# A change to a kernel

A Trainium2 kernel in raw Bass. Each change is traced through the code before it is run; then its result is given, and at the end why.

## The inputs

From the reference program:

~~~python
D_MODEL = 1024
BATCH = 1
SEQ = 1024
DEPTH = 1
CHUNK = 64
Q_BLOCK = 2 * CHUNK
D_MIX = D_MODEL
ATTN_HEADS = 8
HEAD_DIM = 64
D_ATTN = ATTN_HEADS * HEAD_DIM
D_CONV = D_MIX - D_ATTN
CONV_WIDTH = 3
N_EXPERTS = 32
TOP_K = 4
D_EXPERT = D_MODEL
SWIGLU_LIMIT = 7.0
SWIGLU_ALPHA = 1.702
MOE_BLOCK = 128
N_MOD = 6
EPS = 1e-6
SPLITS = (D_ATTN, 2 * D_ATTN, 3 * D_ATTN, 3 * D_ATTN + ATTN_HEADS,
          3 * D_ATTN + ATTN_HEADS + D_CONV, 3 * D_ATTN + ATTN_HEADS + 2 * D_CONV)
D_IN_PROJ = 3 * D_ATTN + ATTN_HEADS + 3 * D_CONV
kernel_name = "hybrid_fox_shortconv_moe_adaln"
_drawn_inputs = setup_inputs
def setup_inputs(seed: int = 0) -> dict:
    key = jax.random.key(seed)
    ks = jax.random.split(key, 20)
    L, D = DEPTH, D_MODEL
    nrm = jax.random.normal
    return {
        "x": nrm(ks[0], (BATCH, SEQ, D), jnp.float32),
        "c": nrm(ks[1], (BATCH, D), jnp.float32),
        "w_ada": nrm(ks[2], (L, D, N_MOD * D), jnp.float32) * (0.5 * D ** -0.5),
        "b_ada": nrm(ks[3], (L, N_MOD * D), jnp.float32) * 0.01,
        "norm1_w": 1.0 + 0.1 * nrm(ks[4], (L, D), jnp.float32),
        "w_in": nrm(ks[5], (L, D, D_IN_PROJ), jnp.float32) * D ** -0.5,
        "b_forget": 3.0 + 0.5 * nrm(ks[6], (L, ATTN_HEADS), jnp.float32),
        "q_norm_w": 1.0 + 0.1 * nrm(ks[7], (L, HEAD_DIM), jnp.float32),
        "k_norm_w": 1.0 + 0.1 * nrm(ks[8], (L, HEAD_DIM), jnp.float32),
        "conv_w": nrm(ks[9], (L, CONV_WIDTH, D_CONV), jnp.float32) * CONV_WIDTH ** -0.5,
        "attn_out_norm_w": 1.0 + 0.1 * nrm(ks[10], (L, D_ATTN), jnp.float32),
        "conv_out_norm_w": 1.0 + 0.1 * nrm(ks[11], (L, D_CONV), jnp.float32),
        "w_out": nrm(ks[12], (L, D_MIX, D), jnp.float32) * D_MIX ** -0.5,
        "norm2_w": 1.0 + 0.1 * nrm(ks[13], (L, D), jnp.float32),
        "w_router": nrm(ks[14], (L, D, N_EXPERTS), jnp.float32) * D ** -0.5,
        "b_router": nrm(ks[15], (L, N_EXPERTS), jnp.float32) * 0.01,
        "w_gate_up": nrm(ks[16], (L, N_EXPERTS, D, 2 * D_EXPERT), jnp.float32) * D ** -0.5,
        "b_gate_up": nrm(ks[17], (L, N_EXPERTS, 2 * D_EXPERT), jnp.float32) * 0.01,
        "w_down": nrm(ks[18], (L, N_EXPERTS, D_EXPERT, D), jnp.float32) * D_EXPERT ** -0.5,
        "b_down": nrm(ks[19], (L, N_EXPERTS, D), jnp.float32) * 0.01,
    }
def setup_inputs(seed=0):
    import zlib
    import numpy as np
    out = dict(_drawn_inputs(seed))
    spreads = {}
    factors = {'b_ada': 3.027,
     'q_norm_w': 3.563,
     'k_norm_w': 3.945,
     'b_router': 6.101,
     'b_gate_up': 29.273,
     'b_down': 35.677}
    for name, (base, spread) in spreads.items():
        noise = np.random.default_rng([zlib.crc32(name.encode()), seed]).standard_normal(out[name].shape)
        drawn = base * np.exp(spread * noise) if base else spread * noise
        out[name] = __import__('jax').numpy.asarray(drawn.astype(out[name].dtype))
    for name, factor in factors.items():
        out[name] = (out[name] * factor).astype(out[name].dtype)
    return out
~~~

## The kernel

This version passes the check below. Parts that the changes do not touch are left out, as marked.

~~~python
import math
from contextlib import ExitStack
import concourse.bass as bass
from concourse import mybir
ALU = mybir.AluOpType
ACT = mybir.ActivationFunctionType
AX_X = mybir.AxisListType.X
F32 = mybir.dt.float32
F32R = mybir.dt.float32r
BF16 = mybir.dt.bfloat16
I32 = mybir.dt.int32
U32 = mybir.dt.uint32
P = 128
EPS = 1e-6
NEG = -(2.0 ** 100)
class Chain:
    def __init__(self, eng, sem, start=0):
        self.eng, self.sem, self.start, self.n = eng, sem, start, 0
    def link(self, ins):
        ins.then_inc(self.sem, 1)
        self.n += 1
        self.eng.wait_ge(self.sem, self.start + self.n)
class Shared:
    def semaphores(self, nc):
        self.held = []
        def sem(name):
            self.held.append(nc.alloc_semaphore(name=name))
            return self.held[-1]
# ... lines 29 to 32 left out
    def release(self, nc):
        nc.clear_and_free_semaphores(self.held)
        nc.all_engine_barrier()
def shared(nc, ctx, a):
    s = Shared()
    s.T, s.D = a["x"].shape[1], a["x"].shape[2]
    s.NT, s.KT = s.T // P, s.D // P
    s.H, s.HD = a["b_forget"].shape[1], a["q_norm_w"].shape[1]
    s.DA, s.DC = s.H * s.HD, a["conv_w"].shape[2]
    s.CT = s.DC // P
    s.E, s.TOPK = a["w_gate_up"].shape[1], 4
    s.GB = 256
    s.HALF = 512
    assert s.T == s.D == 1024 and s.DA == s.DC == 512 and s.HD == 64 and s.E == 32
    def sb(name, shape, dt, stack=ctx):
        return stack.enter_context(nc.sbuf_tensor(name, shape, dt))
    s.sb = sb
    dram = lambda name, shape, dt: nc.dram_tensor(name, shape, dt).ap()
    s.q_d = dram("q_d", [2, s.DA, s.T], F32)
    s.k_d = dram("k_d", [2, s.DA, s.T], F32)
    s.v_d = dram("v_d", [s.T, s.H, 2, s.HD], F32)
    s.extq_d = dram("extq_d", [s.H, 4, s.T], F32)
    s.extk_d = dram("extk_d", [s.H, 4, s.T], F32)
# ... lines 56 to 59 left out
    s.ident = sb("ident", [P, P], F32)
# ... lines 61 to 67 left out
    s.mask = sb("mask", [P, P], F32R)
    s.ident_r = sb("ident_r", [P, P], F32R)
    s.psum = ctx.enter_context(nc.psum_tensor("psum", [P, 8, 512], F32))
    return s
def project_block(nc, s, a):
    T, D, NT, KT, CT, H, HD, HALF = s.T, s.D, s.NT, s.KT, s.CT, s.H, s.HD, s.HALF
    SW = 256
    PIECE = 2
    NP = KT // PIECE
    psum = s.psum
    DA, DC = s.DA, s.DC
# ... lines 79 to 81 left out
    slabs = []
    for base, kind in ((0, "q"), (DA, "k")):
# ... lines 84 to 86 left out
    for j in range(DC // SW):
        for off, kind in ((DC, "gc"), (2 * DC, "u"), (0, "gb")):
            slabs += [(kind, g0 + off + j * SW, SW, j * SW // P)]
    units = []
    for j, (kind, col, w, t0) in enumerate(slabs):
        if kind == "v":
            units += [(j, kind, 0, i, t0) for i in range(NT)]
        else:
            units += [(j, kind, ct, h, t0 + ct) for ct in range(w // P) for h in range(T // HALF)]
    last_unit = {j: n for n, (j, *_) in enumerate(units)}
# ... lines 97 to 100 left out
    with ExitStack() as ctx:
        def sb(name, shape, dt, stack=ctx):
# ... lines 103 to 116 stand in the diff
        vst = [sb(f"a_vst{i}", [P, SW // HD, 2, HD], F32R) for i in range(2)]
        cT, ce = sb("a_cT", [P, KT], F32), sb("a_ce", [P, 2 * KT], F32)
        n1w = sb("a_n1w", [P, KT], F32)
        brow = s.convn[0:1, 2:4, :].rearrange("p a n -> p (a n)")
        mod_row = [sb(f"a_modrow{i}", [1, SW], F32) for i in range(2)]
        shift1, gain1 = sb("a_shift1", [P, KT], F32), sb("a_gain1", [P, KT], F32)
# ... lines 123 to 129 stand in the diff
        nolist = sb("a_nolist", [P, s.E * T // P, 3], I32)
        with ExitStack() as early:
            xin = sb("a_xin", [P, NT, D], F32, early)
        ucv = [sb(f"a_ucv{i}", [P, T + 2], F32) for i in range(2)]
        fz, fa, fe = (sb(f"a_f{i}", [H, HALF], F32) for i in "zae")
        cum = sb("a_cum", [H, T], F32)
        chi, clo = sb("a_chi", [H, T], F32R), sb("a_clo", [H, T], F32R)
        pone, mone = sb("a_pone", [H, T], F32), sb("a_mone", [H, T], F32)
# ... lines 138 to 146 left out
        unit_mm, ev_act, ev_dve = sem("a_unit_mm"), sem("a_ev_act"), sem("a_ev_dve")
        sq_ok, ms_mm, rstd_ok, qn_ok = sem("a_sq_ok"), sem("a_ms_mm"), sem("a_rstd_ok"), sem("a_qn_ok")
        qhi_ok, qlo_ok, vhi_ok = sem("a_qhi_ok"), sem("a_qlo_ok"), sem("a_vhi_ok")
        q_st = [sem(f"a_q_st{i}") for i in range(2)]
        v_st = [sem(f"a_v_st{i}") for i in range(2)]
        fz_ok, fe_ok, fl_ok, ext_ok, ext_st = sem("a_fz_ok"), sem("a_fe_ok"), sem("a_fl_ok"), sem("a_ext_ok"), sem("a_ext_st")
        ylast, csq_ok, cms_mm = sem("a_ylast"), sem("a_csq_ok"), sem("a_cms_mm")
# ... lines 154 to 159 stand in the diff
        def store_q(eng, k):
            j, kind, _, h, tile = units[qk_units[k]]
            dst = s.q_d if kind == "q" else s.k_d
            at = (slice(tile * P, (tile + 1) * P), slice(h * HALF, (h + 1) * HALF))
            eng.wait_ge(qhi_ok, k + 1)
            eng.dma_start(dst[0][at], qhi[k % 2][:, :].bitcast(F32)).then_inc(q_st[k % 2], 16)
            if k >= 2:
                eng.wait_ge(q_st[k % 2], 32 * (k // 2) + 0)
# ... lines 168 to 170 left out
            eng.dma_start(dst[1][at], qlo[k % 2][:, :].bitcast(F32)).then_inc(q_st[k % 2], 16)
        def conv_square(eng, y):
            eng.wait_ge(csq_ok, y + 1)
            nc.tensor.matmul(psum[:, 6 + y % 2, :], chanmean[:, :], sq[y % 2][:, :], start=(y < 2),
                             stop=(y >= 2 * CT - 2), skip_group_check=True).then_inc(cms_mm, 1)
# ... lines 176 to 182 left out
        with nc.Block() as block:
            @block.sync
            def _(sp):
                sp.dma_start(cT[:, :], a["c"].rearrange("a (k p) -> p (a k)", p=P)).then_inc(c_in, 16)
                for r in range(NADA):
                    if r >= 2:
                        sp.wait_ge(ada_mm, r - 1)
                    sp.dma_start(raw[r % 2][:, :, :],
                                 a["w_ada"][0].rearrange("(k p) n -> p k n", p=P)[:, :, r * SW:(r + 1) * SW]
                                 ).then_inc(ada_in[r % 2], 16)
                for j, (_, col, w, _) in enumerate(slabs):
                    if j < 2:
                        sp.wait_ge(ada_mm, NADA - 1 + j)
                    else:
                        sp.wait_ge(wlo_ok, NP * (j - 1))
# ... lines 198 to 203 stand in the diff
                own.link(nc.gpsimd.memset(s.ident[:, :], 0.0))
                own.link(nc.gpsimd.affine_select(out=s.ident[:, :], in_=s.ident[:, :], compare_op=ALU.not_equal,
                                                 fill=1.0, base=0, pattern=[[-1, P]], channel_multiplier=1))
                own.link(nc.gpsimd.memset(headmean[:, :], 0.0))
                for h in range(2):
                    own.link(nc.gpsimd.memset(headmean[64 * h:64 * h + 64, 64 * h:64 * h + 64], 1.0 / s.HD))
                own.link(nc.gpsimd.memset(chanmean[:, :], 1.0 / DC))
                own.link(nc.gpsimd.memset(nolist[:, :, :], 0))
                for c, base in ((1, T), (2, s.TOPK * T)):
                    own.link(nc.gpsimd.iota(nolist[:, :, c:c + 1].rearrange("p (a n) c -> p a (n c)", n=P),
                                            pattern=[[0, s.E * T // P // P], [1, P]], base=base,
                                            channel_multiplier=0))
                own.link(nc.gpsimd.memset(s.ones_row[:, :], 1.0))
                own.link(nc.gpsimd.memset(s.ones_all[:, :], 1.0))
# ... lines 218 to 223 stand in the diff
                    pool.wait_ge(ev_act, evacuated(n)[1])
                    nc.gpsimd.tensor_tensor(sq[k % 2][:, :], qraw[k % 2][:, :], qraw[k % 2][:, :],
                                            ALU.mult).then_inc(sq_ok, 1)
                    if k >= 2:
                        store_q(pool, k - 2)
                store_q(pool, NQK - 2)
                store_q(pool, NQK - 1)
                for m, n in enumerate(v_units):
                    j, _, _, i, t0 = units[n]
                    pool.wait_ge(ev_dve, evacuated(n)[1])
                    g = SW // HD
                    pool.dma_start(s.v_d[i * P:(i + 1) * P, t0 * g:(t0 + 1) * g, :, :], vst[m % 2][:, :, :, :].bitcast(F32)
# ... lines 236 to 243 left out
                for r, (qs, ks) in enumerate(((chi, mone), (clo, mone), (pone, chi), (pone, clo))):
                    for dst, src in ((s.extq_d, qs), (s.extk_d, ks)):
                        v = src[:, :].bitcast(F32) if src in (chi, clo) else src[:, :]
# ... lines 247 to 252 stand in the diff
                    nc.gpsimd.tensor_tensor(sq[k % 2][:, :], s.convn[:, ct, h * HALF:(h + 1) * HALF],
                                            s.convn[:, ct, h * HALF:(h + 1) * HALF], ALU.mult).then_inc(csq_ok, 1)
                pool.wait_ge(ext_st, 16 * 8)
                pool.wait_ge(nolist_st, 16)
                for i in range(2):
                    pool.wait_ge(q_st[i], 16 * NQK)
                    pool.wait_ge(v_st[i], 16 * NV // 2)
            @block.scalar
            def _(act):
# ... lines 262 to 272 left out
                for dst, src in loads:
                    act.dma_start(dst, src).then_inc(small_in, 16)
# ... lines 275 to 287 left out
                def split_hi(j):
                    w = slabs[j][2]
                    act.wait_ge(slab_in[j % 2], 16 * (j // 2 + 1))
                    if j >= 2:
                        act.wait_ge(unit_mm, last_unit[j - 2] + 1)
# ... lines 293 to 303 left out
                def root(k, bank):
                    if k >= 2:
                        act.wait_ge(qn_ok, k - 1)
                    nc.scalar.activation(rstd[k % 2][:, :], psum[:, bank + k % 2, :], ACT.Sqrt,
                                         bias=s.eps[:, :]).then_inc(rstd_ok, 1)
                def q_hi(k):
                    act.wait_ge(qn_ok, k + 1)
                    if k >= 2:
                        act.wait_ge(q_st[k % 2], 32 * (k // 2))
                    nc.scalar.activation(qhi[k % 2][:, :], stage[k % 2][:, :], ACT.Copy).then_inc(qhi_ok, 1)
                k = m = 0
                for n, (j, kind, ct, h, tile) in enumerate(units):
                    if n and units[n - 1][0] != j and 1 <= j < len(slabs) - 1:
                        split_hi(j + 1)
                    act.wait_ge(unit_mm, n + 1) if kind in ON_ACT or kind in "vf" else None
                    src = psum[:, n % 4, :]
                    if kind in "qk":
                        if k >= 2:
                            act.wait_ge(qn_ok, k - 1)
                        nc.scalar.activation(qraw[k % 2][:, :], src, ACT.Copy).then_inc(ev_act, 1)
# ... lines 324 to 344 left out
                for h in range(2):
                    act.wait_ge(cms_mm, 2 * CT - 1 + h)
                    root(NQK + h, 6)
            @block.vector
            def _(dve):
# ... lines 350 to 353 left out
                nc.vector.tensor_tensor(s.csilu[:, :], cT[:, :], ce[:, 0:KT], ALU.mult).then_inc(csilu_ok, 1)
                def xn(i):
# ... lines 356 to 358 left out
                    nc.vector.tensor_scalar(xin[:, i, :], xin[:, i, :], rs[:, NT + i:NT + i + 1], None,
                                            ALU.mult).then_inc(xnorm, 1)
# ... lines 361 to 363 left out
                for r in range(NADA):
# ... lines 365 to 367 left out
                    nc.vector.tensor_tensor(mod_row[r % 2][:, :], psum[0:1, r % 4, 0:SW],
                                            brow[:, r * SW:(r + 1) * SW], ALU.add).then_inc(modrow_ok, 1)
# ... lines 370 to 372 left out
                nc.vector.scalar_tensor_tensor(gain1[:, :], psum[:, 4, KT:2 * KT], 1.0, n1w[:, :],
                                               ALU.add, ALU.mult).then_inc(mod_ok, 1)
                dve.wait_ge(mod_ok, 2)
                def split_lo(j):
                    w = slabs[j][2]
                    for q in range(NP):
                        dve.wait_ge(whi_ok, NP * j + q + 1)
                        part = slice(PIECE * q, PIECE * (q + 1))
                        nc.vector.tensor_tensor(wlo[j % 2][:, part, 0:w], raw[j % 2][:, part, 0:w],
                                                whi[j % 2][:, part, 0:w].bitcast(F32), ALU.subtract).then_inc(wlo_ok, 1)
# ... lines 383 to 388 left out
                for u in range(2):
                    for kt in range(KT):
# ... lines 391 to 394 left out
                        nc.vector.tensor_scalar(h32[n % 2][:, :], psum[:, 5 + n % 3, :], gain1[:, kt:kt + 1],
                                                shift1[:, kt:kt + 1], ALU.mult, ALU.add).then_inc(h32_ok, 1)
# ... lines 397 to 400 left out
                def norm_qk(k):
                    kind = units[qk_units[k]][1]
                    dve.wait_ge(rstd_ok, k + 1)
# ... lines 404 to 407 left out
                    nc.vector.scalar_tensor_tensor(stage[k % 2][:, :], qraw[k % 2][:, :], qkw[:, w:w + 1],
                                                   rstd[k % 2][:, :], ALU.mult, ALU.mult).then_inc(qn_ok, 1)
                k = m = 0
                for n, (j, kind, ct, h, tile) in enumerate(units):
# ... lines 412 to 417 left out
                    src = psum[:, n % 4, :]
                    part = slice(h * HALF, (h + 1) * HALF)
# ... lines 420 to 424 left out
                    elif kind == "f":
                        dve.wait_ge(unit_mm, n + 1)
                        if h:
                            dve.wait_ge(fl_ok, 1)
                        nc.vector.tensor_scalar(fz[:, :], src[0:H, :], bf[:, 0:1], None, ALU.add).then_inc(fz_ok, 1)
# ... lines 430 to 446 left out
                    elif kind == "u":
                        dve.wait_ge(unit_mm, n + 1)
                        own.link(nc.vector.tensor_tensor(ucv[tile % 2][:, 2 + h * HALF:2 + (h + 1) * HALF], src,
                                                         s.convn[:, tile, part], ALU.mult))
                        dve.sem_inc(ev_dve, 1)
                        if h:
                            uc = ucv[tile % 2]
                            own.link(nc.vector.tensor_scalar(s.convn[:, tile, :], uc[:, 0:T], cvw[:, 0, tile:tile + 1],
                                                             None, ALU.mult))
                            for tap in (1, 2):
                                own.link(nc.vector.scalar_tensor_tensor(s.convn[:, tile, :], uc[:, tap:tap + T],
                                                                        cvw[:, tap, tile:tile + 1], s.convn[:, tile, :],
                                                                        ALU.mult, ALU.add))
                    elif kind == "gb":
                        dve.wait_ge(unit_mm, n + 1)
# ... lines 462 to 475 stand in the diff
                pe.wait_ge(consts, 1)
                for r in range(NADA):
# ... lines 478 to 480 left out
                    for k in range(KT):
                        mm = nc.tensor.matmul(psum[0:1, r % 4, 0:SW], s.csilu[:, k:k + 1], raw[r % 2][:, k, :],
# ... lines 483 to 499 left out
                for n, (j, kind, ct, h, tile) in enumerate(units):
# ... lines 501 to 514 left out
                    mm.then_inc(unit_mm, 1)
                    if n and units[n - 1][1] in "qk":
                        pe.wait_ge(sq_ok, k + 1)
                        if k >= 2:
                            pe.wait_ge(rstd_ok, k - 1)
# ... lines 520 to 527 left out
def attention_block(nc, s, a):
    T, D, NT, KT, H, HD = s.T, s.D, s.NT, s.KT, s.H, s.HD
# ... lines 530 to 547 left out
        for at, i in ((0, 6), (1, 7), (4, 8), (5, 9), (6, 10), (7, 11), (9, 12), (11, 13)):
            if NT * h + i < BLOCKS:
                scored[per_head * h + at].append(NT * h + i)
    early = range(6)
# ... lines 552 to 565 left out
    at_ring = {x: r for r, x in enumerate(ring)}
    with ExitStack() as ctx:
# ... lines 568 to 591 stand in the diff
        def probs(n):
            h, i = n // NT, n % NT
            return pr_short[:, i, :] if i < QB else pr_long[h % 2][:, i - QB, :]
        def scores_bank(n):
            L = (n % NT + 1) * P
            return psum[:, 2 * (n % 2):2 * (n % 2) + 2, :].rearrange("p b n -> p (b n)")[:, 0:L]
# ... lines 598 to 604 stand in the diff
                    sp.dma_start(q1[i][0:HD, :].bitcast(F32), s.q_d[0, rows, :]).then_inc(qk_in[i], 16)
# ... lines 606 to 621 stand in the diff
                sp.wait_ge(slab_in, 16)
# ... lines 623 to 632 stand in the diff
                    k, at = r % KT, 2 * D + r // KT * PW
                    pool.dma_start(wp[r % 2][:, :], a["w_ada"][0, k * P:(k + 1) * P, at:at + PW]).then_inc(wp_in[r % 2], 16)
# ... lines 635 to 637 left out
                for r in range(NPIECE):
                    cols = slice(r // KT * PW, (r // KT + 1) * PW)
                    pool.wait_ge(wp_in[r % 2], 16 * (r // 2 + 1))
                    k = r % KT
                    own.link(nc.gpsimd.tensor_tensor(wp[r % 2][:, :], wp[r % 2][:, :],
                                                     s.csilu[:, k:k + 1].broadcast_to([P, PW]), ALU.mult))
                    own.link(nc.gpsimd.tensor_tensor(s.modacc[:, cols], s.modacc[:, cols], wp[r % 2][:, :], ALU.add))
# ... lines 645 to 647 left out
            def _(act):
# ... lines 649 to 675 left out
                for n in scored[NCH - 1]:
                    exp(n)
# ... lines 678 to 691 stand in the diff
                def finish(u):
                    h, i0 = u // 2, QB * (u % 2)
                    n0 = NT * h + i0
                    dve.wait_ge(fold_mm, u + 1)
                    nc.vector.reciprocal(rl[:, n0:n0 + QB], rsum[:, n0:n0 + QB]).then_inc(rl_ok, 1)
                    dve.wait_ge(rl_ok, u + 1)
                    bank = TB + at_ring["out", u] % 3
                    nc.vector.tensor_tensor(s.attn[:, i0:i0 + QB, h * HD:(h + 1) * HD],
                                            psum[:, bank, 0:QB * HD].rearrange("p (a n) -> p a n", n=HD),
                                            rl[:, n0:n0 + QB].rearrange("p (a n) -> p a n", n=1)
                                            .broadcast_to([P, QB, HD]), ALU.mult).then_inc(o_ok, 1)
                for n in early:
                    lowest(n)
                for c in range(NCH):
# ... lines 706 to 708 left out
                                            pthi[c % R][:, 0:w].bitcast(F32), ALU.subtract).then_inc(ptlo_ok, 1)
                    if finished(c) is not None:
# ... lines 711 to 716 stand in the diff
                def ring_free(r):
                    if r < 0:
                        return
                    kind, x = ring[r]
                    pe.wait_ge(ptlo_ok if kind == "chunk" else o_ok, x + 1)
                def scores(n):
# ... lines 723 to 730 stand in the diff
                    for c0 in range(0, L, 512):
                        w = min(512, L - c0)
                        to = psum[:, 2 * (n % 2) + c0 // 512, 0:w]
                        diag = c0 + w == L
                        rows = slice(i * P, (i + 1) * P)
                        nc.tensor.matmul(to, q1[g][:, rows], k1[g][:, c0:c0 + w], start=True, stop=False)
                        mm = nc.tensor.matmul(to, q2[g][:, rows], k2[g][:, c0:c0 + w], start=False, stop=not diag)
                        if diag:
                            mm = nc.tensor.matmul(to[:, w - P:w], s.ident_r[:, :], s.mask[:, :],
# ... lines 740 to 751 left out
                def values(c):
# ... lines 753 to 755 left out
                    if kt == 0:
                        if u % 2 == 0:
                            pe.wait_ge(v_in[g], 16 * (h // 2 + 1))
# ... lines 759 to 762 left out
                    for part in (pthi, ptlo):
                        mm = nc.tensor.matmul(psum[:, OB, at:QB * P], vhl[g][:, kt, :], part[c % R][:, 0:QB * P - at],
                                              start=(kt == 0 and part is pthi), stop=(last and part is ptlo),
                                              skip_group_check=True)
                    mm.then_inc(pv_mm, 1)
                def fold_out(u):
                    r = at_ring["out", u]
                    ring_free(r - 3)
# ... lines 771 to 779 stand in the diff
                    turn(c)
                    if finished(c) is not None:
# ... lines 782 to 789 left out
def mixer_block(nc, s, a):
    T, D, NT, KT, CT, E, K4 = s.T, s.D, s.NT, s.KT, s.CT, s.E, s.TOPK
    psum = s.psum
    SL = 512
    NS = D // SL
    PIECE = 2
    NP = KT // PIECE
    with ExitStack() as ctx:
        def sb(name, shape, dt):
            return ctx.enter_context(nc.sbuf_tensor(name, shape, dt))
        sem = s.semaphores(nc)
        wraw = s.slab
        whi = [sb(f"c_whi{i}", [P, KT, SL], F32R) for i in range(NS)]
        wlo = [sb(f"c_wlo{i}", [P, KT, SL], F32R) for i in range(NS)]
        gate1 = sb("c_gate1", [P, D], F32)
        awbc = sb("c_awbc", [P, s.DA], F32)
        n2bc = sb("c_n2bc", [P, D], F32)
        gain2, shift2 = sb("c_gain2", [P, D], F32), sb("c_shift2", [P, D], F32)
# ... lines 808 to 818 stand in the diff
        st = [sb(f"c_st{i}", [P, 8], F32) for i in range(2)]
        lg = sb("c_lg", [P, E], F32)
# ... lines 821 to 826 left out
        tri, ones_bf = sb("c_tri", [P, P], BF16), sb("c_ones_bf", [P, P], BF16)
        iota_e = sb("c_iota_e", [P, E], F32)
# ... lines 829 to 835 stand in the diff
        consts, pool_own = sem("c_consts"), sem("c_pool_own")
        bc_mm, bc_ok, gain_ok = sem("c_bc_mm"), sem("c_bc_ok"), sem("c_gain_ok")
# ... lines 838 to 860 left out
        with nc.Block() as block:
            @block.sync
            def _(sp):
                for dst, src in ((n2bc[:, :], a["norm2_w"].broadcast_to([P, D])),
# ... lines 865 to 867 left out
                    sp.dma_start(dst, src).then_inc(small_in, 16)
# ... lines 869 to 872 left out
                def step(t, b):
# ... lines 874 to 893 left out
            def _(pool):
# ... lines 895 to 897 left out
                own.link(nc.gpsimd.affine_select(out=tri32, in_=tri32, compare_op=ALU.is_gt, fill=0.0, base=0,
                                                 pattern=[[1, P]], channel_multiplier=-1))
# ... lines 900 to 907 left out
                def step(t, b):
# ... lines 909 to 921 left out
            def _(act):
                def split(j):
                    if j:
                        act.wait_ge(w_in, 16 * j)
                    for q in range(NP):
                        part = slice(PIECE * q, PIECE * (q + 1))
                        nc.scalar.activation(whi[j][:, part, :], wraw[:, part, :], ACT.Copy).then_inc(whi_ok, 1)
# ... lines 929 to 934 left out
                def mean_square(i, b):
# ... lines 936 to 940 left out
                    nc.scalar.activation(st[b][:, 1:2], st[b][:, 0:1], ACT.Sqrt, bias=s.eps[:, :],
                                         scale=1.0 / s.DA).then_inc(ars_ok, 1)
                    nc.scalar.activation(cthi[b][:, :, :], s.convn[:, :, bass.ds(i * P, P)], ACT.Copy).then_inc(athi_ok, 1)
                def attention_hi(i, b):
                    act.wait_ge(at_mm, i + 1)
                    nc.scalar.activation(athi[b][:, :], psum[:, 4, :], ACT.Copy).then_inc(athi_ok, 1)
# ... lines 947 to 961 left out
                def step(t, b):
# ... lines 963 to 978 left out
            def _(dve):
                for j in range(NS):
                    for q in range(NP):
                        part = slice(PIECE * q, PIECE * (q + 1))
                        dve.wait_ge(whi_ok, NP * j + q + 1)
                        nc.vector.tensor_tensor(wlo[j][:, part, :], wraw[:, part, :],
                                                whi[j][:, part, :].bitcast(F32), ALU.subtract).then_inc(wlo_ok, 1)
                    if j == 0:
# ... lines 987 to 989 left out
                        nc.vector.scalar_tensor_tensor(gain2[:, :], psum[:, 6:8, :].rearrange("p b n -> p (b n)"), 1.0,
                                                       n2bc[:, :], ALU.add, ALU.mult).then_inc(gain_ok, 1)
                dve.wait_ge(bc_ok, 3)
                dve.wait_ge(gain_ok, 1)
                def attention_norm(i, b):
# ... lines 995 to 998 left out
                    nc.vector.scalar_tensor_tensor(an[b][:, :], s.attn[:, bass.ds(i, 1), :].rearrange("p a n -> p (a n)"),
                                                   row[:, 2:3], awbc[:, :], ALU.mult, ALU.mult).then_inc(an_ok, 1)
                    dve.wait_ge(athi_ok, 2 * i + 1)
                    nc.vector.tensor_tensor(ctlo[b][:, :, :], s.convn[:, :, bass.ds(i * P, P)],
                                            cthi[b][:, :, :].bitcast(F32), ALU.subtract).then_inc(at_ok, 1)
# ... lines 1004 to 1007 left out
                def residual(i, b):
# ... lines 1009 to 1012 left out
                    nc.vector.tensor_tensor(xn2[b][:, :], y, gate1[:, :], ALU.mult).then_inc(gated, 1)
# ... lines 1014 to 1070 left out
                def step(t, b):
# ... lines 1072 to 1104 left out
            def _(pe):
# ... lines 1106 to 1154 left out
                def step(t, b):
# ... lines 1156 to 1171 left out
def expert_block(nc, s, a, out):
    T, D, KT, E = s.T, s.D, s.KT, s.E
    psum = s.psum
    F = a["w_down"].shape[2]
    SL, GB = 512, s.GB
    GU, DN = 2 * F // SL, D // SL
    NRAW, NW = 6, 4
    KH = KT // 2
# ... lines 1180 to 1185 left out
    with ExitStack() as ctx:
        def sb(name, shape, dt):
            return ctx.enter_context(nc.sbuf_tensor(name, shape, dt))
        sem = s.semaphores(nc)
# ... lines 1190 to 1192 left out
        whi = [sb(f"d_whi{i}", [P, KH, SL], F32R) for i in range(NW)]
        wlo = [sb(f"d_wlo{i}", [P, KH, SL], F32R) for i in range(NW)]
# ... lines 1195 to 1200 left out
        two = sb("d_two", [1, 1], I32)
# ... lines 1202 to 1204 left out
        athi = [sb(f"d_athi{b}", [P, KT, P], F32R) for b in range(2)]
        atlo = [sb(f"d_atlo{b}", [P, KT, P], F32R) for b in range(2)]
# ... lines 1207 to 1217 left out
        b_in, consts, pool_own = sem("d_b_in"), sem("d_consts"), sem("d_pool_own")
# ... lines 1219 to 1267 left out
        with nc.Block() as block:
            @block.sync
            def _(sp):
# ... lines 1271 to 1274 left out
                def load(e, g, n):
                    j, h = HALVES[n]
                    vacated(g, n)
                    if j < GU:
                        at = (j % 2) * F + (j // 2) * SL
                        src = gu[bass.ds(e, 1), h, :, :, at:at + SL]
                    else:
                        at = (j - GU) * SL
                        src = dn[bass.ds(e, 1), h, :, :, at:at + SL]
                    sp.dma_start(raw[n % NRAW], src.rearrange("e p k n -> (e p) k n")).then_inc(raw_in[n % NRAW], 16)
# ... lines 1285 to 1406 left out
            def _(act):
                def split(g, n):
                    act.wait_ge(raw_in[n % NRAW], 32 * g + 16 * (n // NRAW) + 16)
                    for q in range(2):
                        part = slice(2 * q, 2 * q + 2)
# ... lines 1412 to 1460 left out
            def _(dve):
# ... lines 1462 to 1469 left out
                def split(g, n):
                    for q in range(2):
                        part = slice(2 * q, 2 * q + 2)
                        dve.wait_ge(whi_ok, 2 * NH * g + 2 * n + q + 1)
                        nc.vector.tensor_tensor(wlo[n % NW][:, part, :], raw[n % NRAW][:, part, :],
                                                whi[n % NW][:, part, :].bitcast(F32), ALU.subtract).then_inc(wlo_ok, 1)
                def times_sigmoid(g, i, b, sh):
                    dve.wait_ge(sg_ok, pair_count(g, i, b, sh))
                    nc.vector.scalar_tensor_tensor(glu[b][:, :], psum[:, 2 * ((2 * i) % 3) + b, :], LIMIT, sg[b][:, :],
                                                   ALU.min, ALU.mult).then_inc(glu_ok, sh)
# ... lines 1480 to 1483 left out
                def activated(g, i, b, sh):
                    dve.wait_ge(glu_ok, pair_count(g, i, b, sh))
                    dve.wait_ge(up_ok, UP_CRED + pair_count(g, i, b, sh))
                    nc.vector.scalar_tensor_tensor(act_t[b][:, :], glu[b][:, :], CAP, up[b][:, :],
                                                   ALU.min, ALU.mult).then_inc(act_ok, sh)
# ... lines 1489 to 1494 left out
                def output(g, jd, b, sh):
# ... lines 1496 to 1499 left out
                    nc.vector.scalar_tensor_tensor(yst[b][:, cols], psum[:, 2 * ((GU + jd) % 3) + b, :],
                                                   roww[b][:, 0:1], s.gate2[:, cols], ALU.mult,
                                                   ALU.mult).then_inc(y_ok, sh)
# ... lines 1503 to 1551 left out
            def _(pe):
# ... lines 1553 to 1579 left out
                def half(g, n, b, sh, blocks):
# ... lines 1581 to 1612 left out
                def body(e, gs, g, blocks):
# ... lines 1614 to 1622 left out
                    for n in range(2, NH):
# ... lines 1624 to 1632 left out
                        for b in range(blocks):
                            half(g, n, b, sh, blocks)
# ... lines 1635 to 1637 left out
def build(nc, arrays, out):
    with ExitStack() as ctx:
        ctx.enter_context(nc.allow_non_contiguous_dma(reason="vectors of up to 4 KB, turned to columns"))
        s = shared(nc, ctx, arrays)
# ... lines 1642 to 1647 stand in the diff
            s.modacc = s.sb("modacc", [P, 4 * s.D], F32, mixer)
            attention_block(nc, s, arrays)
# ... lines 1650 to 1673 left out
~~~

## The check

Each version is built for the chip and then run in the instruction-level simulator with its race detector on. The run must end, and the outputs must be finite and agree with the reference within bounds. A version can fail by a data race, a semaphore race, a deadlock, NaN or inf, wrong values, a read of memory that it has not written, or a refusal by the build. The simulator fills memory that was never written with NaN and refuses most reads of bytes that still belong to an earlier tile.

## Change 1, to the kernel above

~~~diff
--- before.py
+++ after.py
@@ -103,14 +103,14 @@
             return stack.enter_context(nc.sbuf_tensor(name, shape, dt))
         sem = s.semaphores(nc)
         raw = [s.slab[:, :, i * SW:(i + 1) * SW] for i in range(2)]
-        whi = [sb(f"a_whi{i}", [P, KT, SW], F32R) for i in range(2)]
-        wlo = [sb(f"a_wlo{i}", [P, KT, SW], F32R) for i in range(2)]
+        whi, wlo = ([sb("a_" + n, [P, KT, SW], F32R), held.rearrange("p a (k n) -> p (a k) n", n=SW)]
+                    for n, held in (("whi", s.early[0]), ("wlo", s.early[1])))
         hhi = sb("a_hhi", [P, KT, T], F32R)
         hlo = sb("a_hlo", [P, KT, T], F32R)
         h32 = [sb(f"a_h32_{i}", [P, HALF], F32) for i in range(2)]
         qraw = [sb(f"a_qraw{i}", [P, HALF], F32) for i in range(2)]
         sq = [sb(f"a_sq{i}", [P, HALF], F32) for i in range(2)]
-        rstd = [sb(f"a_rstd{i}", [P, HALF], F32) for i in range(2)]
+        rstd = [s.crs[:, i, :] for i in range(2)]
         stage = [sb(f"a_stage{i}", [P, HALF], F32) for i in range(2)]
         qhi = [sb(f"a_qhi{i}", [P, HALF], F32R) for i in range(2)]
         qlo = [sb(f"a_qlo{i}", [P, HALF], F32R) for i in range(2)]
@@ -123,7 +123,7 @@
         qkw = sb("a_qkw", [P, 2], F32)
         bf = sb("a_bf", [H, 1], F32)
         cvw = sb("a_cvw", [P, 3, CT], F32)
-        cnw = sb("a_cnw", [P, CT], F32)
+        cnw = s.cnw
         ss, rs = sb("a_ss", [P, NT], F32), sb("a_rs", [P, 2 * NT], F32)
         headmean = sb("a_headmean", [P, P], F32)
         chanmean = sb("a_chanmean", [P, P], F32)
@@ -154,6 +154,7 @@
         xrs_ok = sem("a_xrs_ok")
         dve_own, pool_own = sem("a_dve_own"), sem("a_pool_own")
         nolist_st = sem("a_nolist_st")
+        pad_ok, early_in = sem("a_pad_ok"), sem("a_early_in")
         qk_units = [n for n, u in enumerate(units) if u[1] in "qk"]
         v_units = [n for n, u in enumerate(units) if u[1] == "v"]
         NQK, NV = len(qk_units), len(v_units)
@@ -198,6 +199,20 @@
                     sp.dma_start(raw[j % 2][:, :, 0:w],
                                  a["w_in"][0].rearrange("(k p) n -> p k n", p=P)[:, :, col:col + w]
                                  ).then_inc(slab_in[j % 2], 16)
+                assert (len(slabs) - 2) % 2 == 1 and slabs[-1][0] == "gb"
+                sp.wait_ge(unit_mm, last_unit[len(slabs) - 2] + 1)
+                for i in range(2):
+                    sp.wait_ge(q_st[i], 16 * NQK)
+                q1, k1, q2, k2 = (s.early[n // 2][:, n % 2, :].bitcast(F32) for n in range(4))
+                for dst, src in ((q1[0:HD, :], s.q_d[0, 0:HD, :]), (q1[HD:P, :], s.q_d[1, 0:HD, :]),
+                                 (k1[0:HD, :], s.k_d[0, 0:HD, :]), (k1[HD:P, :], s.k_d[0, 0:HD, :]),
+                                 (q2[0:HD, :], s.q_d[0, 0:HD, :]), (k2[0:HD, :], s.k_d[1, 0:HD, :])):
+                    sp.dma_start(dst, src).then_inc(early_in, 16)
+                sp.wait_ge(pad_ok, 1)
+                sp.wait_ge(ext_st, 16 * 8)
+                for dst, src in ((q2, s.extq_d), (k2, s.extk_d)):
+                    sp.dma_start(dst[HD:HD + 4, :], src[0, :, :]).then_inc(early_in, 16)
+                sp.wait_ge(early_in, 16 * 8)
             @block.gpsimd
             def _(pool):
                 own = Chain(pool, pool_own)
@@ -218,6 +233,13 @@
                 own.link(nc.gpsimd.memset(s.eps[:, :], EPS))
                 pool.sem_inc(consts, 1)
                 pool.dma_start(s.list_d.rearrange("(p n) a -> p n a", p=P), nolist[:, :, :]).then_inc(nolist_st, 16)
+                own.link(nc.gpsimd.memset(sq[0][:, 0:P], 0.0))
+                own.link(nc.gpsimd.affine_select(out=sq[0][:, 0:P], in_=sq[0][:, 0:P], compare_op=ALU.is_ge, fill=-NEG,
+                                                 base=0, pattern=[[-1, P]], channel_multiplier=1))
+                own.link(nc.gpsimd.tensor_copy(s.mask[:, :], sq[0][:, 0:P]))
+                own.link(nc.gpsimd.tensor_copy(s.ident_r[:, :], s.ident[:, :]))
+                for half in (slice(0, HD), slice(HD, P)):
+                    own.link(nc.gpsimd.tensor_copy(s.fold[half, :], s.ident[half, half]))
                 for k, n in enumerate(qk_units):
                     if k >= 2:
                         pool.wait_ge(ms_mm, k - 1)
@@ -247,6 +269,11 @@
                         pool.dma_start(dst[:, r, :], v).then_inc(ext_st, 16)
                 for k in range(2 * CT):
                     ct, h = k // 2, k % 2
+                    if k == 2 * CT - 4:
+                        pool.wait_ge(unit_mm, last_unit[len(slabs) - 2] + 1)
+                        pool.wait_ge(csq_ok, k)
+                        nc.gpsimd.memset(s.early[1][HD:P, :, :].bitcast(F32), 0.0).then_inc(pad_ok, 1)
+                        pool.wait_ge(pad_ok, 1)
                     pool.wait_ge(ylast, k + 1)
                     if k >= 2:
                         pool.wait_ge(cms_mm, k - 1)
@@ -462,14 +489,6 @@
                         own.link(nc.vector.tensor_tensor(s.convn[:, tile, part], src, s.convn[:, tile, part], ALU.mult))
                         dve.sem_inc(ev_dve, 1)
                         dve.sem_inc(ylast, 1)
-                dve.wait_ge(csq_ok, 2 * CT)
-                for h in range(2):
-                    dve.wait_ge(rstd_ok, NQK + 1 + h)
-                    own.link(nc.vector.reciprocal(rstd[h][:, :], rstd[h][:, :]))
-                    for ct in range(CT):
-                        part = slice(h * HALF, (h + 1) * HALF)
-                        own.link(nc.vector.scalar_tensor_tensor(s.convn[:, ct, part], s.convn[:, ct, part],
-                                                                cnw[:, ct:ct + 1], rstd[h][:, :], ALU.mult, ALU.mult))
             @block.tensor
             def _(pe):
                 pe.wait_ge(csilu_ok, 1)
@@ -568,24 +587,20 @@
         def sb(name, shape, dt):
             return ctx.enter_context(nc.sbuf_tensor(name, shape, dt))
         sem = s.semaphores(nc)
-        q1 = [sb(f"b_q1_{i}", [P, T], F32R) for i in range(2)]
-        k1 = [sb(f"b_k1_{i}", [P, T], F32R) for i in range(2)]
-        q2 = [sb(f"b_q2_{i}", [P, T], F32R) for i in range(2)]
-        k2 = [sb(f"b_k2_{i}", [P, T], F32R) for i in range(2)]
+        q1, k1, q2, k2 = ([s.early[n // 2][:, n % 2, :], sb("b_" + name, [P, T], F32R)]
+                          for n, name in enumerate(("q1", "k1", "q2", "k2")))
         vhl = [sb(f"b_vhl{i}", [P, NT, 2 * HD], F32R) for i in range(2)]
         pr_short = sb("b_pr_short", [P, QB, QB * P], F32)
         pr_long = [sb(f"b_pr_long{i}", [P, QB, T], F32) for i in range(2)]
         pthi = [sb(f"b_pthi{i}", [P, QB * P], F32R) for i in range(R)]
         ptlo = [sb(f"b_ptlo{i}", [P, QB * P], F32R) for i in range(R)]
         outT = [sb(f"b_outT{i}", [P, QB * P], F32) for i in range(2)]
-        fold = sb("b_fold", [P, HD], F32)
         mn, rsum, rl = (sb("b_" + n, [P, BLOCKS], F32) for n in ("mn", "rsum", "rl"))
-        mask32 = sb("b_mask32", [P, P], F32)
         wp = [sb(f"b_wp{i}", [P, PW], F32) for i in range(2)]
         q1_in, qk_in, ext_in, v_in = ([sem(f"b_{n}{i}") for i in range(2)] for n in ("q1_in", "qk_in", "ext_in", "v_in"))
         slab_in, bada_in = sem("b_slab_in"), sem("b_bada_in")
         wp_in = [sem(f"b_wp_in{i}") for i in range(2)]
-        mask_ok, const_ok, pad_ok, pool_own = sem("b_mask_ok"), sem("b_const_ok"), sem("b_pad_ok"), sem("b_pool_own")
+        pad_ok, pool_own, conv_own = sem("b_pad_ok"), sem("b_pool_own"), sem("b_conv_own")
         s_mm, mn_ok, exp_ok = sem("b_s_mm"), sem("b_mn_ok"), sem("b_exp_ok")
         pt_mm, pthi_ok, ptlo_ok, pv_mm = sem("b_pt_mm"), sem("b_pthi_ok"), sem("b_ptlo_ok"), sem("b_pv_mm")
         outT_ok, fold_mm, rl_ok, o_ok = sem("b_outT_ok"), sem("b_fold_mm"), sem("b_rl_ok"), sem("b_o_ok")
@@ -598,7 +613,11 @@
         with nc.Block() as block:
             @block.sync
             def _(sp):
-                for h in range(H):
+                def load_values(h):
+                    sp.dma_start(vhl[h % 2][:, :, :].bitcast(F32),
+                                 s.v_d[:, h, :, :].rearrange("(t p) s n -> p t (s n)", p=P)).then_inc(v_in[h % 2], 16)
+                load_values(0)
+                for h in range(1, H):
                     i, rows = h % 2, slice(h * HD, (h + 1) * HD)
                     if h >= 2:
                         sp.wait_ge(s_mm, NT * (h - 1))
@@ -606,16 +625,15 @@
                     sp.dma_start(q1[i][HD:P, :].bitcast(F32), s.q_d[1, rows, :]).then_inc(qk_in[i], 16)
                     for half in (0, HD):
                         sp.dma_start(k1[i][half:half + HD, :].bitcast(F32), s.k_d[0, rows, :]).then_inc(qk_in[i], 16)
-                    if h == 0:
-                        sp.wait_ge(pad_ok, 4)
+                    if h == 1:
+                        sp.wait_ge(pad_ok, 2)
                     sp.dma_start(q2[i][0:HD, :].bitcast(F32), s.q_d[0, rows, :]).then_inc(qk_in[i], 16)
                     sp.dma_start(k2[i][0:HD, :].bitcast(F32), s.k_d[1, rows, :]).then_inc(qk_in[i], 16)
                     for dst, src in ((q2, s.extq_d), (k2, s.extk_d)):
                         sp.dma_start(dst[i][HD:HD + 4, :].bitcast(F32), src[h, :, :]).then_inc(ext_in[i], 16)
                     if h >= 2:
                         sp.wait_ge(pv_mm, through(2 * h - 3))
-                    sp.dma_start(vhl[i][:, :, :].bitcast(F32),
-                                 s.v_d[:, h, :, :].rearrange("(t p) s n -> p t (s n)", p=P)).then_inc(v_in[i], 16)
+                    load_values(h)
                     if h == 1:
                         sp.dma_start(s.slab[:, :, :], a["w_out"][0].rearrange("(k p) n -> p k n", p=P)[:, :, 0:s.HALF]
                                      ).then_inc(slab_in, 16)
@@ -623,10 +641,6 @@
             @block.gpsimd
             def _(pool):
                 own = Chain(pool, pool_own)
-                nc.gpsimd.memset(mask32[:, :], 0.0).then_inc(mask_ok, 1)
-                pool.wait_ge(mask_ok, 1)
-                nc.gpsimd.affine_select(out=mask32[:, :], in_=mask32[:, :], compare_op=ALU.is_ge, fill=-NEG, base=0,
-                                        pattern=[[-1, P]], channel_multiplier=1).then_inc(mask_ok, 1)
                 own.link(nc.gpsimd.memset(s.modacc[:, :], 0.0))
                 pool.dma_start(s.modacc[0:1, :], a["b_ada"][0:1, 2 * D:6 * D]).then_inc(bada_in, 16)
                 def fetch(r):
@@ -678,14 +692,18 @@
                 copy_out(NU - 1)
             @block.vector
             def _(dve):
-                for i in range(2):
-                    nc.vector.memset(q2[i][HD:P, :].bitcast(F32), 0.0).then_inc(pad_ok, 1)
-                    nc.vector.memset(k2[i][HD:P, :].bitcast(F32), 0.0).then_inc(pad_ok, 1)
-                for half in (slice(0, HD), slice(HD, P)):
-                    nc.vector.tensor_copy(fold[half, :], s.ident[half, half]).then_inc(const_ok, 1)
-                dve.wait_ge(mask_ok, 2)
-                nc.vector.tensor_copy(s.mask[:, :], mask32[:, :]).then_inc(const_ok, 1)
-                nc.vector.tensor_copy(s.ident_r[:, :], s.ident[:, :]).then_inc(const_ok, 1)
+                for x in (q2, k2):
+                    nc.vector.memset(x[1][HD:P, :].bitcast(F32), 0.0).then_inc(pad_ok, 1)
+                own = Chain(dve, conv_own)
+                def conv_norm(step):
+                    h, n = step // 8, step % 8
+                    if n < 4:
+                        part = s.crs[:, h, n * P:(n + 1) * P]
+                        own.link(nc.vector.reciprocal(part, part))
+                    else:
+                        part = s.convn[:, n - 4, h * s.HALF:(h + 1) * s.HALF]
+                        own.link(nc.vector.scalar_tensor_tensor(part, part, s.cnw[:, n - 4:n - 3], s.crs[:, h, :],
+                                                                ALU.mult, ALU.mult))
                 def lowest(n):
                     dve.wait_ge(s_mm, n + 1)
                     nc.vector.tensor_reduce(mn[:, n:n + 1], scores_bank(n), AX_X, ALU.min).then_inc(mn_ok, 1)
@@ -711,6 +729,8 @@
                         finish(finished(c))
                     for n in scored[c]:
                         lowest(n)
+                    if c % 6 == 3:
+                        conv_norm(c // 6)
                 finish(NU - 1)
             @block.tensor
             def _(pe):
@@ -723,8 +743,10 @@
                     h, i = n // NT, n % NT
                     g = h % 2
                     if i == 0:
-                        pe.wait_ge(qk_in[g], 96 * (h // 2 + 1))
-                        pe.wait_ge(ext_in[g], 32 * (h // 2 + 1))
+                        loaded = (h + 1) // 2
+                        if loaded:
+                            pe.wait_ge(qk_in[g], 96 * loaded)
+                            pe.wait_ge(ext_in[g], 32 * loaded)
                     if n >= 2:
                         pe.wait_ge(exp_ok, n - 1)
                     L = (i + 1) * P
@@ -771,9 +793,8 @@
                     pe.wait_ge(outT_ok, u + 1)
                     for j in range(QB):
                         mm = nc.tensor.matmul(psum[:, TB + r % 3, j * HD:(j + 1) * HD], outT[u % 2][:, j * P:(j + 1) * P],
-                                              fold[:, :], start=True, stop=True)
+                                              s.fold[:, :], start=True, stop=True)
                     mm.then_inc(fold_mm, 1)
-                pe.wait_ge(const_ok, 4)
                 for n in early:
                     scores(n)
                 for c in range(NCH):
@@ -808,11 +829,10 @@
         wr = sb("c_wr", [P, KT, E], F32)
         brbc = sb("c_brbc", [P, E], F32)
         xt = [sb(f"c_xt{i}", [P, D], F32) for i in range(2)]
-        an = [sb(f"c_an{i}", [P, s.DA], F32) for i in range(2)]
-        athi = [sb(f"c_athi{i}", [P, s.DA], F32R) for i in range(2)]
-        atlo = [sb(f"c_atlo{i}", [P, s.DA], F32R) for i in range(2)]
-        cthi = [sb(f"c_cthi{i}", [P, CT, P], F32R) for i in range(2)]
-        ctlo = [sb(f"c_ctlo{i}", [P, CT, P], F32R) for i in range(2)]
+        an = [s.crs[:, i, :] for i in range(2)]
+        athi, atlo = ([s.early[0][:, n, i * s.DA:(i + 1) * s.DA] for i in range(2)] for n in range(2))
+        cthi, ctlo = ([s.early[1][:, n, i * s.DA:(i + 1) * s.DA].rearrange("p (a n) -> p a n", n=P)
+                       for i in range(2)] for n in range(2))
         xn2 = [sb(f"c_xn2_{i}", [P, D], F32) for i in range(2)]
         h2T = [sb(f"c_h2T{i}", [P, KT, P], F32) for i in range(2)]
         dump, adump = sb("c_dump", [P, D], F32), sb("c_adump", [P, s.DA], F32)
@@ -829,7 +849,7 @@
         entry = [[sb(f"c_entry{i}_{r}", [P, 3], I32) for r in range(K4)] for i in range(2)]
         tokf = sb("c_tokf", [P, NT], F32)
         slot = [[sb(f"c_slot{i}_{r}", [P, 1], I32) for r in range(K4)] for i in range(2)]
-        cnt = sb("c_cnt", [1, 6 * E], F32)
+        cnt = s.modacc[0:1, 0:6 * E]
         w_in, small_in, slab_in = sem("c_w_in"), sem("c_small_in"), sem("c_slab_in")
         x_in = [sem(f"c_x_in{i}") for i in range(2)]
         whi_ok, wlo_ok = sem("c_whi_ok"), sem("c_wlo_ok")
@@ -1642,6 +1662,10 @@
         s.slab = s.sb("slab", [P, s.KT, s.HALF], F32)
         with ExitStack() as mixer:
             s.convn = s.sb("convn", [P, s.CT, s.T], F32, mixer)
+            s.early = [s.sb(f"early{i}", [P, 2, s.T], F32R, mixer) for i in range(2)]
+            s.crs = s.sb("crs", [P, 2, s.HALF], F32, mixer)
+            s.cnw = s.sb("cnw", [P, s.CT], F32, mixer)
+            s.fold = s.sb("fold", [P, s.HD], F32, mixer)
             project_block(nc, s, arrays)
             s.release(nc)
             s.attn = s.sb("attn", [P, s.NT, s.DA], F32, mixer)
~~~

### Trace

1. Hunks in order.
 - Projection buffers: `whi`/`wlo` slot 1 become views of `s.early[0]`/`s.early[1]`; `rstd` becomes `s.crs`; `cnw` becomes `s.cnw`.
 - New semaphores `a_pad_ok` and `a_early_in`.
 - SP: eight head-0 loads into `s.early`.
 - Pool: builds `s.mask`, `s.ident_r`, `s.fold`, using `sq[0]` as scratch; at `k == 2 * CT - 4` a memset of `early[1]` rows 64..127.
 - DVE: the convolution normalisation is removed from projection.
 - Attention: slot 0 of q1/k1/q2/k2 is `s.early`; `fold`, `mask32`, `mask_ok`, `const_ok` go; head-0 loads go; wait counts change; `conv_norm` is added.
 - Mixer: `an`, `athi`, `atlo`, `cthi`, `ctlo` live in `crs`/`early`; `cnt` lives in `modacc`.
 - Build: five tensors on the `mixer` stack.

2. View shapes. `early` is [128, 2, 1024]; `"p a (k n) -> p (a k) n"` with n=256 gives 2·4 = 8 rows of 256, which is [P, KT, SW]. As attention operands, `s.early[n // 2][:, n % 2, :]` gives q1, k1 in `early[0]` and q2, k2 in `early[1]`, each [128, 1024]. In the mixer, 512-column halves match `s.DA`, and the rearranged halves are [P, 4, 128] = [P, CT, P]. All stay F32R. Shapes agree.

3. When is `early` free of weights? The diff's assertion fixes slab count parity: `(len(slabs) - 2) % 2 == 1`, with the last slab "gb". So the last-but-one slab uses slot 1 and the last uses slot 0, which is still its own tensor. SP waits `unit_mm` for `last_unit[len(slabs) - 2] + 1`. Those matmuls are the last readers; the skill's TensorE page says matmuls complete in program order, so the count covers all of that slab. The ACT write of `whi` and the DVE read of it precede those matmuls. No later split touches slot 1.

4. Are the DRAM sources landed? q/k have four slabs of 256 columns, two column tiles and two halves: NQK = 16. Each parity of `q_st` gets 8 units × 2 DMAs × 16 = 256 = `16 * NQK`. That is the full total, so no partial count from mixed DMAs can satisfy it. `ext_st` receives 4 × 2 DMAs = `16 * 8`, also total. SP issues six loads and two ext loads, then waits `16 * 8` on `early_in`. Every load finishes inside the block.

5. Does the memset collide with the loads? It covers partitions 64..127 of both rows of `early[1]`; q2 and k2 loads cover 0..63 there, and the ext loads to 64..67 come after `sp.wait_ge(pad_ok, 1)`. Rows 68..127 stay zero for heads 2, 4, 6, because later loads write only 0..67. `early[0]` is fully covered by q1 (two halves) and k1 (two halves). Nothing is left unwritten.

6. Can Pool's new wait hang? 2·CT − 4 = 4. At k=4 Pool waits for the second "u" slab. Trips 0..3 have already issued, and `csq_ok` 4 comes from them. `ylast` reaches 5 only from the second "gb" slab, which follows that "u" slab on PE. So Pool would in any case have waited for a later point; the new wait is weaker. Squares 0..3, which PE may want earlier, do not depend on it. SP's waits come after its final slab load was issued, so they starve nothing in that block. No cycle.

7. Mask construction. `memset`, `affine_select`, `tensor_copy` into F32R, each linked, so Pool's cores are ordered by completion. Values 0, 1 and 2^100 are exact. `s.ident` was finished earlier in the same chain. `fold` halves keep input and output on the same partitions. All are SBUF operands, legal for GpSimd. The scratch `sq[0]` is written earlier than its first square at k=0; the printed users are Pool's squares and `conv_square`, all later. Whether an omitted line uses `sq` before that is not visible.

8. Removed DVE tail. It waited `csq_ok` 8 so that `convn` was not overwritten under Pool's squares, and `rstd_ok` 17 and 18. The normalisation now runs in the next block, after the release barrier. `root(NQK + h, 6)` leaves sqrt values in `crs[:, 0]` and `crs[:, 1]`; k=16 and 17 wait `qn_ok` 15 and 16, so the final q/k uses of `rstd` are done. PE's `conv_square` still consumes `csq_ok` and ACT still consumes `cms_mm`. The question is whether ACT's last root is complete at block exit, since nobody now waits `rstd_ok` 18. The exit code is not printed. The attention block already ends on DVE's `finish(NU - 1)`, whose `o_ok` nobody printed awaits in full and whose `s.attn` the mixer reads; a Block exit that did not complete engine work would break that too. This is evidence rather than proof.

9. `conv_norm` coverage. It needs 16 steps: per half, four reciprocals of 128 columns, then four products. `at` reaches 11 in `per_head * h + at`, and a head has 4 + 8 = 12 key chunks, so NCH = 96. `c % 6 == 3` yields c = 3, 9, …, 93, hence steps 0..15. Step 0 is h=0 n=0; step 7 uses `cnw[:, 3:4]` on tile 3; step 8 starts h=1; step 15 is tile 3, h=1. Reciprocals 0..3 precede products 4..7, each linked, so the Vector page's warning about same-engine stale reads is met. Both SBUF tensor inputs start at partition 0. No printed attention line touches `convn` or `crs`.

10. Attention counts. Slot 1 serves h = 1, 3, 5, 7 and slot 0 serves 2, 4, 6. `loaded = (h + 1) // 2` gives 0, 1, 1, 2, 2, 3, 3, 4 for h = 0..7, matching the number of loads issued into slot h % 2. Six DMAs make 96 and two make 32. `pad_ok` gets two memsets, both slot 1, and SP waits 2 at h=1. `load_values(0)` precedes the loop, so `v_in` still reaches `16 * (h // 2 + 1)`. Refill of slot 0 at h=2 waits `s_mm` 8, all head-0 scores. The removed `const_ok` wait guarded data now finished before the block.

11. Mixer reuse. `early` was last read by head 6 scores and `crs` by step 15, both in the preceding block. `cnt` overlays `modacc[0:1, 0:192]`, the first broadcast columns. DVE waits `bc_ok` 3 and `gain_ok` 1 before its steps, so a write of `cnt` from those steps follows the broadcasts. The `cnt` lines are omitted; an early memset of it would be harmful, but none is printed.

12. Space. Projection exchanges 16 KiB for 16 KiB and 4 KiB for 4 KiB, and adds only `fold`, 256 bytes. Its printed peak with the late tensors is near 205,436 bytes plus 1,536 for `ident`, `mask`, `ident_r`, against about 212,800; the omitted shared tensors prevent a full total. Attention gains 4,096 + 16 − 512 bytes. The mixer trades 20,480 for 20,480, adds 272, and drops 768.

13. Weighing. No fault is established. The riskiest new access is PE's unguarded head-0 read of `early`, closed by `sp.wait_ge(early_in, 16 * 8)` before block exit. Residual doubt sits with `cnt` in `modacc`, the `sq[0]` scratch, and projection space. The forecast is a pass.

Verdict before the run: it passes the check (chance of passing: 80 in 100).

### Result

The version passed the check. It also gave the right result on a Trainium2 chip.

## Why change 1 passed

A near version failed with a data race:

~~~text
RaceCondition: Serialization hazard (Pool instruction with Q7 core 4 writing SBUF partitions 64-79 then Pool instruction with Q7 core 0 writing SBUF partitions 64-79): the earlier instruction is Pool instruction #120 and engine Pool is only synchronized with Pool instructions through #119 when the current instruction issues; two Q7 cores both reading, or both writing, the same 16 SBUF partitions at the same time can corrupt data and hang the Pool engine (seen on trn2 hardware). Make the Pool engine wait for the earlier instruction's completion before it issues the current one.
Earlier instruction:
[cut]
~~~

From that version to this one:

~~~diff
--- before.py
+++ after.py
@@ -272,5 +272,7 @@
                     if k == 2 * CT - 4:
                         pool.wait_ge(unit_mm, last_unit[len(slabs) - 2] + 1)
+                        pool.wait_ge(csq_ok, k)
                         nc.gpsimd.memset(s.early[1][HD:P, :, :].bitcast(F32), 0.0).then_inc(pad_ok, 1)
+                        pool.wait_ge(pad_ok, 1)
                     pool.wait_ge(ylast, k + 1)
                     if k >= 2:
~~~

The place most easily broken is the Pool memset of `s.early[1][HD:P, :, :]` among the squares. The message has core 0 writing partitions 64-79, so the Q7 cores of a Pool compute instruction are counted from the operand's start partition. The memset starts at 64, so its core 0 writes partitions 64-79. A square starts at partition 0, so its core 4 writes 64-79. The GPSIMD page says consecutive Pool instructions are no barrier between cores, and the message forbids two cores writing the same 16 partitions at once, whatever the buffers.

At `k == 2 * CT - 4` = 4, squares 0..3 have been issued, each incrementing `csq_ok` by 1, so `pool.wait_ge(csq_ok, k)` waits for 4 and completes square 3 before the memset. The near version lacked it. Its message shows core 4 then core 0 on 64-79, with Pool synchronized only through #119. The pair is likely square 3 as #120 and then the memset.

`pool.wait_ge(pad_ok, 1)` closes the mirror case, the memset followed by square 4. Removing that line alone was not run. The one other new Pool write that starts at 64, the second `s.fold` copy, sits in `own.link`, which waits for completion. The chip gave the right result for this version.

The trace in hindsight. The forecast was right. The deciding place was only grazed: step 5 tested the memset against the DMA loads, and step 6 tested the `csq_ok` wait only for a hang. Neither asked which Q7 cores touch partitions 64-79, so the hazard that felled the near version was never closed. Step 7 relied on linked completion for the `fold` copies, which holds. Steps 7, 8, 11 and 12 rested partly on left-out lines: uses of `sq[0]`, the Block exit, the `cnt` lines and the shared tensors. The pass settles the space doubt, and shows no fault from the other three in the simulated run.

To carry over. When a change puts a GpSimd compute instruction starting at a non-zero partition among ones starting at 0, check that Pool waits for completion on both sides of it, even where the buffers differ, because different Q7 cores then serve the same 16 partitions.
